# A change to a kernel

A Trainium2 kernel in raw Bass. Each change is traced through the code before it is run; then its result is given, and at the end why.

## The inputs

From the reference program:

~~~python
D_MODEL = 1024
BATCH = 1
SEQ = 1024
DEPTH = 1
DEC_BATCH = 8
DEC_SEQ = 16
PAST_LEN = 256
CHUNK = 64
HEAD_DIM = 64
ATTN_SCALE = HEAD_DIM ** -0.5
NEG_INF = -1e30
EPS = 1e-6
A_HEADS = 8
A_WIDTH = A_HEADS * HEAD_DIM
A_BACK_CHUNKS = 8
A_PAST = A_BACK_CHUNKS * CHUNK
A_BAND = (A_BACK_CHUNKS + 1) * CHUNK
REL_CLIP = 256
REL_SIZE = (CHUNK - 1) + REL_CLIP + 1
B_HEADS = 8
B_KV_HEADS = 2
B_GROUP = B_HEADS // B_KV_HEADS
B_WIDTH = B_HEADS * HEAD_DIM
B_KV_WIDTH = B_KV_HEADS * HEAD_DIM
B_WINDOW = 128
B_BACK_CHUNKS = B_WINDOW // CHUNK
B_PAST = B_BACK_CHUNKS * CHUNK
B_BAND = (B_BACK_CHUNKS + 1) * CHUNK
MIX_WIDTH = A_WIDTH + B_WIDTH
IN_WIDTH = 3 * A_WIDTH + B_WIDTH + 2 * B_KV_WIDTH
PEER_HEADS = 8
N_KEYS = 128
N_EXPERTS = N_KEYS * N_KEYS
PEER_TOPK = 16
D_KEY = 256
D_HALF = D_KEY // 2
PEER_BLOCK = 128
kernel_name = "hymba_chunk_band_swa_peer_stream_step"
_drawn_inputs = setup_inputs
def setup_inputs(seed: int = 0) -> dict:
    key = jax.random.key(seed)
    ks = jax.random.split(key, 20)
    f32 = jnp.float32
    la = min(A_PAST, PAST_LEN)
    lb = min(B_WINDOW, PAST_LEN)
    def nrm(k, shape, scale):
        return jax.random.normal(k, shape, f32) * scale
    return {
        "x_prompt": nrm(ks[0], (BATCH, SEQ, D_MODEL), 1.0),
        "x_sample": nrm(ks[1], (DEC_BATCH, DEC_SEQ, D_MODEL), 1.0),
        "cache_a_k": nrm(ks[2], (DEPTH, DEC_BATCH, la, A_HEADS, HEAD_DIM), 1.0),
        "cache_a_v": nrm(ks[3], (DEPTH, DEC_BATCH, la, A_HEADS, HEAD_DIM), 1.0),
        "cache_b_k": nrm(ks[4], (DEPTH, DEC_BATCH, lb, B_KV_HEADS, HEAD_DIM), 1.0),
        "cache_b_v": nrm(ks[5], (DEPTH, DEC_BATCH, lb, B_KV_HEADS, HEAD_DIM), 1.0),
        "norm1_g": 1.0 + nrm(ks[6], (DEPTH, D_MODEL), 0.02),
        "w_in": nrm(ks[7], (DEPTH, D_MODEL, IN_WIDTH), D_MODEL ** -0.5),
        "rel_bias": nrm(ks[8], (DEPTH, A_HEADS, REL_SIZE), 0.1),
        "sinks": nrm(ks[9], (DEPTH, B_HEADS), 0.5),
        "out_norm_a_g": 1.0 + nrm(ks[10], (DEPTH, A_WIDTH), 0.02),
        "out_norm_b_g": 1.0 + nrm(ks[11], (DEPTH, B_WIDTH), 0.02),
        "w_out": nrm(ks[12], (DEPTH, MIX_WIDTH, D_MODEL), MIX_WIDTH ** -0.5),
        "norm2_g": 1.0 + nrm(ks[13], (DEPTH, D_MODEL), 0.02),
        "w_query": nrm(ks[14], (DEPTH, D_MODEL, PEER_HEADS * D_KEY), D_MODEL ** -0.5),
        "sub_keys": nrm(ks[15], (DEPTH, PEER_HEADS, 2, N_KEYS, D_HALF), D_HALF ** -0.5),
        "expert_u": nrm(ks[16], (DEPTH, N_EXPERTS, D_MODEL), D_MODEL ** -0.5),
        "expert_v": nrm(ks[17], (DEPTH, N_EXPERTS, D_MODEL), PEER_HEADS ** -0.5),
        "norm_f_g": 1.0 + nrm(ks[18], (D_MODEL,), 0.02),
    }
def setup_inputs(seed=0):
    import zlib
    import numpy as np
    out = dict(_drawn_inputs(seed))
    spreads = {}
    factors = {'out_norm_a_g': 9.629, 'out_norm_b_g': 9.61, 'norm2_g': 8.95, 'norm_f_g': 8.414}
    for name, (base, spread) in spreads.items():
        noise = np.random.default_rng([zlib.crc32(name.encode()), seed]).standard_normal(out[name].shape)
        drawn = base * np.exp(spread * noise) if base else spread * noise
        out[name] = __import__('jax').numpy.asarray(drawn.astype(out[name].dtype))
    for name, factor in factors.items():
        out[name] = (out[name] * factor).astype(out[name].dtype)
    return out
~~~

## The kernel

This version passes the check below. Parts that the changes do not touch are left out, as marked.

~~~python
import concourse.bass as bass
from concourse import mybir
from concourse.alu_op_type import AluOpType as ALU
from contextlib import ExitStack
F32 = mybir.dt.float32
U32 = mybir.dt.uint32
BF16 = mybir.dt.bfloat16
ACT = mybir.ActivationFunctionType
AX_X = mybir.AxisListType.X
P = 128
D = 1024
KD = D // P
HD = 64
H = 8
AW = H * HD
NT_PROMPT = 8
NT = 9
W_IN = 3 * AW + AW + 4 * HD
A_BLK = 5
A_KEYS = A_BLK * P
B_KEYS = 2 * P
STREAMS = 8
FR = 16
CA = 256
CB = 128
EPS = 1e-6
SCALE = HD ** -0.5
NEG = -1e30
LOWEST = -3.0e38
NKEYS = 128
TOPK = 16
ROWS = [TOPK // (i + 1) for i in range(TOPK)]
CAND = sum(ROWS)
SLOTS = H * TOPK
RING = 10
FIRST_BLOCK = 4
QSP = 2
FOURS = SLOTS // 4
COLLECT_AT, SQUARES_AT, FINISH_AT = 0, 4, 5
STEP_LENGTH = {"halves": 4, "sums": 6, "best": 3, "experts": 6}
SELECTION = []
# ... lines 42 to 78 stand in the diff
slot, spent = 0, 0
for s in SELECTION:
    while slot < 7 and spent >= FIRST_SHARE[slot]:
        slot, spent = slot + 1, 0
    FIRST_AT[slot][spent >= FIRST_LEAD[slot]].append(s)
    spent += STEP_LENGTH[s[0]]
ARENA = 56000
V_RING, VB_RING = 6, 3
Z_IN = 3 * AW + P
BLOCKS = (0, 1, 3, 4, 2)
PIECES = range(5)
FILL = ((2, 4), (2, 4), (4, 2), (2, 4), (2, 2), (2, 2), (2, 2), (2, 2))
FILL_SAMPLE = ((2, 6), (2, 6), (2, 6), (2, 6), (2, 6), (0, 0), (0, 0), (0, 0))
def fill(t, m, behind):
    counts = FILL if t + 1 < NT_PROMPT else FILL_SAMPLE
    first = sum(sum(c) for c in counts[:m]) + (counts[m][0] if behind else 0)
    return [(i // KD, i % KD) for i in range(first, first + counts[m][behind])]
def ends(t, m, behind):
    return [k for k, j in fill(t, m, behind) if j == KD - 1]
OUT_ORDER = ((1, 0, 2), (1, 1, 3), (0, 0, 6), (0, 1, 7))
OUT_ORDER_SAMPLE = ((1, 0, 0), (1, 1, 1), (0, 0, 6), (0, 1, 7))
S_A, S_B = slice(0, CA + FR), slice(CA + 2 * FR, CA + 3 * FR + CB)
S_KEYS = S_B.stop
class Chain:
    def __init__(self, eng, sem):
# ... lines 104 to 108 left out
    def mark(self, ins):
        ins.then_inc(self.sem, 1)
        self.n += 1
# ... lines 112 to 117 left out
def invert_rms(dve, ch, r, squares, tmp, width):
    v, q = tmp[:, 0, :], tmp[:, 1, :]
    ch.mark(dve.tensor_scalar(v, squares, 1.0 / width, EPS, ALU.mult, ALU.add))
    ch.mark(dve.reciprocal(r, r))
    ch.settle()
    ch.mark(dve.tensor_tensor(q, r, r, ALU.mult))
    ch.settle()
    ch.mark(dve.tensor_tensor(q, q, v, ALU.mult))
    ch.settle()
    ch.mark(dve.tensor_scalar(q, q, -0.5, 1.5, ALU.mult, ALU.add))
    ch.settle()
    ch.mark(dve.tensor_tensor(r, r, q, ALU.mult))
    ch.settle()
def build(nc, ins, outs):
# ... lines 132 to 134 left out
    h_dram = nc.dram_tensor("h_scratch", (NT * P, D), F32, kind="Internal").ap()
    ctx = ExitStack()
    with ctx:
        def sem(name):
            return ctx.enter_context(nc.semaphore(name))
        PS = ctx.enter_context(nc.psum_tensor("PS", [P, 8, 512], F32))
        ident_t = ctx.enter_context(nc.sbuf_tensor("ident", [P, P], F32))
        ident = ident_t[:, :]
# ... lines 143 to 163 left out
        w_out_sb = carve(KD, D)
# ... lines 165 to 185 left out
        x_2 = carve(D)
# ... lines 187 to 208 left out
        x_sb = [carve(D), carve(D), x_2]
# ... lines 210 to 217 left out
        Q_FIRST, K_FIRST = 2, 3
# ... lines 219 to 286 left out
        uv = [arena_t[:, RING_AT + 2 * D * ((r + FIRST_BLOCK) % RING):][:, 0:2 * D] for r in range(RING)]
        assert STATE_AT == RING_AT + 2 * D * RING
        def carve_parts():
            return [carve(D // 2).bitcast(BF16) for _ in range(3)]
        top[0] = STATE_AT
        hb_1, hb_2 = carve(D), carve(D)
        parts_1 = carve_parts()
        top[0] += D // 2
        gf_bc = carve(D)
        expert_T1 = carve(SLOTS).bitcast(U32)
        gate_T1 = carve(SLOTS)
        a_dot = [carve(4) for _ in range(2)]
        a_gelu = [carve(4) for _ in range(2)]
        wz = [carve(4, 63) for _ in range(2)]
        assert top[0] <= ROWS_AT, (top[0], ROWS_AT)
        top[0] = ROWS_AT
        hb_0 = carve(D)
        s_sb = carve(8, P)
        x2 = carve(D)
        qT2 = carve(2 * QSP, P)
        s_left = carve(P)
        g2_bc = carve(D)
        x2T = carve(KD, P)
        x2T_flat = x2T.rearrange("p a b -> p (a b)")
        parts_0 = carve_parts()
        rank = carve(CAND)
        shared = carve(TOPK * CAND + 2 * H * CAND)
# ... lines 314 to 320 stand in the diff
        c_left = s_left[:, 0:CAND]
        fv = carve(H, TOPK)
        fi_u = carve(H, TOPK).bitcast(U32)
        fi = carve(H, TOPK)
        eidx = carve(SLOTS)
        gate = carve(SLOTS)
        expert_T = [carve(SLOTS).bitcast(U32), expert_T1]
        gate_T = [carve(SLOTS), gate_T1]
        gden = carve(H)
        pick = carve(P // 2).bitcast(BF16)
        ss2 = carve(2)
        rstd2 = carve(2)
        newton2 = carve(2, 1)
        hb = [hb_0, hb_1, hb_2]
        parts = [parts_0, parts_1]
        ACC, Q_BANK, K_BANK = 0, 6, 7
        g2_in = sem("g2_in")
        gf_in = sem("gf_in")
        h_in = [sem(f"h_in{p}") for p in range(3)]
        rank_ready = sem("rank_ready")
        zeros_ready = sem("zeros_ready")
        pick_ready = sem("pick_ready")
        ss2_ready = sem("ss2_ready")
        rms2_ready = sem("rms2_ready")
        x2_ready = sem("x2_ready")
        split_ready = sem("split_ready")
        x2T_psum = sem("x2T_psum")
# ... lines 348 to 351 left out
        key_ready = sem("key_ready")
# ... lines 353 to 357 left out
        turn_psum = sem("turn_psum")
        gate_T_ready = sem("gate_T_ready")
        routed = sem("routed")
# ... lines 361 to 374 left out
        with nc.Block() as block:
            @block.sync
            def _(sp):
# ... lines 378 to 428 left out
                for t in range(NT_PROMPT):
                    if t >= 4:
                        store_kv(t)
                    if t >= 1:
                        store_h(t - 1)
                        if t + 2 < NT:
                            rows = x_prompt[(t + 2) * P:(t + 3) * P, :] if t + 2 < NT_PROMPT else x_sample
                            sp.dma_start(x_sb[(t + 2) % 3], rows).then_inc(x_in[(t + 2) % 3], 16)
                    if t + 2 < NT:
# ... lines 438 to 444 left out
                sp.wait_ge(proj_psum, 5 * NT)
                sp.dma_start(g2_bc, g2[0:1, :].broadcast_to([P, D])).then_inc(g2_in, 16)
# ... lines 447 to 472 left out
                sp.dma_start(gf_bc, gf[0:1, :].broadcast_to([P, D])).then_inc(gf_in, 16)
                for t in range(NT):
                    if t >= 1:
                        store(t - 1)
                        if t + 2 < NT:
# ... lines 478 to 480 left out
                store(NT - 1)
                sp.wait_ge(y_stored, 16 * NT)
            @block.gpsimd
            def _(pool):
                ch = Chain(pool, pool_chain)
                ch.mark(pool.memset(ident, 0.0))
# ... lines 487 to 489 left out
                pool.affine_select(out=ident, in_=ident, compare_op=ALU.not_equal, fill=1.0, base=0,
# ... lines 491 to 507 left out
                for t in range(1, NT):
# ... lines 509 to 514 left out
                ch.mark(pool.memset(pick, 0.0))
                ch.settle()
                for i, z in enumerate(wz):
# ... lines 518 to 522 left out
                for t in range(NT):
                    pool.wait_ge(routed, t + 1)
                    for o in range(SLOTS):
# ... lines 526 to 528 left out
                        if n == 0:
                            pool.wait_ge(do_psum, STREAMS)
                            pool.wait_ge(ssq_psum, NT)
                        if n == RING - FIRST_BLOCK:
                            pool.wait_ge(wo_psum, 4 * NT)
                        if n >= RING and (n - RING) % 4 == 0:
                            pool.wait_ge(four_used, (n - RING) // 4 + 1)
                        pool.indirect_dma_start(
                            out=uv[r], out_offset=None, in_=experts,
                            in_offset=bass.IndirectOffsetOnAxis(ap=expert_T[t % 2][:, tok:tok + 1], axis=0))\
                            .then_inc(uv_in[r], 16)
            @block.scalar
            def _(act):
                def norm(t):
# ... lines 543 to 547 left out
                    act.activation(rstd[:, 0:1], ss[:, 0:1], ACT.Sqrt, bias=eps, scale=1.0 / D).then_inc(rms_ready, 1)
                def piece(t, k):
# ... lines 550 to 559 left out
                    elif c == 4:
                        act.activation(vb_ring[t % VB_RING], PS[:, UNIT, P:2 * P], ACT.Copy, scale=scale)
                        act.activation(z[:, 3 * AW:Z_IN], PS[:, UNIT, 0:P], ACT.Copy, scale=scale).then_inc(z_ready, 1)
                    else:
                        at = {0: 0, 1: AW, 3: 2 * AW}[c]
                        act.activation(z[:, at:at + AW], PS[:, UNIT, :], ACT.Copy, scale=scale).then_inc(z_ready, 1)
                def queries(t):
                    for i, (bank, half) in enumerate(((0, 0), (PT, 1))):
# ... lines 568 to 604 left out
                def stream(b):
                    for r in range(2):
                        s = sc_s[2 * (b % 2) + r]
                        for g, cols in enumerate((S_A, S_B)):
# ... lines 609 to 622 left out
                def stream_normalise(b):
                    q = b % 2
                    act.wait_ge(drcp_ready, b + 1)
                    for r in range(2):
                        for g, cols in enumerate((S_A, S_B)):
                            w, c = sc_s[2 * q + r][:, cols], 4 * q + 2 * g + r
                            act.activation(w, w, ACT.Copy, scale=rcp[:, c:c + 1]).then_inc(dp_ready, 1)
                def route(t, step, k=0):
                    p = t % 2
                    queries_in, keys_in = (Q_FIRST, K_FIRST) if t == 0 else (Q_BANK, K_BANK)
                    if step == "norm":
                        act.wait_ge(h_in[t % 3], 16 * (t // 3) + 16)
                        act.activation(x2 if t else x2T_flat, hb[t % 3], ACT.Square, accum_out=ss2[:, 0:1]).then_inc(ss2_ready, 1)
                        act.wait_ge(ss2_ready, t + 1)
                        act.activation(rstd2[:, 0:1], ss2[:, 0:1], ACT.Sqrt, bias=eps, scale=1.0 / D)\
                           .then_inc(rms2_ready, 1)
                    if step == "x2T":
                        act.wait_ge(x2T_psum, t + 1)
                        act.copy(x2T_flat, flat(PT if t == 0 else Q_BANK)).then_inc(x2T_ready, 1)
                    if step == "q":
                        act.wait_ge(q_psum, 4 * t + k + 1)
                        act.copy(qT2.rearrange("p a b -> p (a b)"), PS[:, queries_in, :]).then_inc(q_ready, 1)
                    if step == "keys":
                        act.wait_ge(key_psum, 4 * t + k + 1)
                        if t == 0 and k == 0:
                            act.wait_ge(h_stored, 16 * NT_PROMPT)
                        if 4 * t + k >= 2:
                            act.wait_ge(halves_done, 4 * t + k - 1)
                        at = 4 * (k % 2)
                        act.copy(s_sb[:, at:at + 4, :].rearrange("p a b -> p (a b)"), PS[:, keys_in, :])\
                           .then_inc(key_ready, 1)
                    if step == "gates":
                        act.wait_ge(g_shift, t + 1)
                        act.activation(gate, gate, ACT.Exp).then_inc(g_exp, 1)
                    if step == "turned":
                        act.wait_ge(turn_psum, 2 * t + 2)
                        act.copy(gate_T[p], PS[:, keys_in, 0:P]).then_inc(gate_T_ready, 1)
                        act.wait_ge(gate_T_ready, t + 1)
                def squares(t):
                    act.wait_ge(acc_free, t + 1)
                    act.wait_ge(split_ready, 3 * min(t + 3, NT))
                    act.wait_ge(x2T_psum, min(t + 3, NT))
                    act.activation(x2, hb[t % 3], ACT.Square, accum_out=ss2[:, 1:2]).then_inc(ssf_ready, 1)
                    act.wait_ge(ssf_ready, t + 1)
                    act.activation(rstd2[:, 1:2], ss2[:, 1:2], ACT.Sqrt, bias=eps, scale=1.0 / D)\
                       .then_inc(rmsf_ready, 1)
                act.wait_ge(ident_ready, 2)
                norm(0)
# ... lines 671 to 673 left out
                norm(1)
                for t in range(NT_PROMPT):
# ... lines 676 to 690 left out
                    if t + 1 == NT_PROMPT:
                        route(0, "norm")
                    out_rms(t)
                    if t + 2 < NT:
                        norm(t + 2)
                route(0, "x2T")
                stream(0)
                stream_normalise(0)
                route(0, "q", 0)
                for b in range(STREAMS):
                    if b + 1 < STREAMS:
                        stream(b + 1)
                    stream_turned(b)
                    if b < 4:
                        route(0, "keys", b)
                    if b + 1 < STREAMS:
                        stream_normalise(b + 1)
                    if b < 3:
                        route(0, "q", b + 1)
                output(NT_PROMPT, 0, OA)
                output(NT_PROMPT, 1, OB_SAMPLE)
                route(0, "gates")
                out_rms(NT_PROMPT)
                route(0, "turned")
# ... lines 715 to 729 stand in the diff
                        if n >= 2:
                            act.wait_ge(four_used, n - 1)
                        for g in range(4):
                            tok = 32 * g + f
                            act.activation(wz[n % 2][:, g, 31:32], a_gelu[n % 2][:, g:g + 1], ACT.Copy,
                                           scale=gate_T[t % 2][:, tok:tok + 1]).then_inc(wgt_ready, 1)
                squares(NT - 1)
            @block.vector
            def _(dve):
                ch = Chain(dve, dve_chain)
                def norm(t):
                    dve.wait_ge(rms_ready, t + 1)
                    if t:
                        dve.wait_ge(z_ready, 5 * t)
                    invert_rms(dve, ch, rstd[:, 0:1], ss[:, 0:1], newton[:, :, 0:1], D)
                    dve.sem_inc(rstd_ready, 1)
                def keys(t):
                    slot = slice(t * P, (t + 1) * P)
                    k_to = k_all[:, :, slot] if t < NT_PROMPT else k_new
                    dve.wait_ge(qkT_psum, 4 * t + 2)
                    dve.tensor_copy(k_to, PS[:, 1, :].rearrange("p (a b) -> p a b", a=4)).then_inc(kT_ready, 1)
                    dve.wait_ge(qkT_psum, 4 * t + 4)
                    dve.tensor_copy(kb_all[:, slot] if t < NT_PROMPT else kb_new, PS[:, SSQ, 0:P]).then_inc(kT_ready, 1)
                def out_rms(t):
# ... lines 754 to 788 left out
                def normalise(t, m):
                    w, pair = width(t, m), slice(2 * m, 2 * m + 2)
                    dve.wait_ge(e_ready, 2 * (8 * t + m) + 2)
                    if m >= 4:
                        dve.wait_ge(es_ready, 4 * t + m - 3)
                        ch.mark(dve.tensor_tensor(den[:, pair], den[:, pair], es[:, 2 * m - 8:2 * m - 6], ALU.add))
                        ch.settle()
                    ch.mark(dve.reciprocal(rcp[:, pair], den[:, pair]))
# ... lines 797 to 800 left out
                def stream(b):
# ... lines 802 to 805 left out
                    for r in range(2):
                        for g, (cols, floor) in enumerate(((S_A, LOWEST), (S_B, sink_sb[:, H + r:H + r + 1]))):
# ... lines 808 to 816 left out
                def stream_reciprocals(b):
# ... lines 818 to 820 left out
                    ch.mark(dve.tensor_tensor(den[:, 4 * q + 2:4 * q + 4], den[:, 4 * q + 2:4 * q + 4], es[:, 2 * q:2 * q + 2],
# ... lines 822 to 824 left out
                def dot(t, o):
# ... lines 826 to 829 left out
                    if n >= 8 and n % 4 == 0:
                        dve.wait_ge(gelu_ready, n // 4 - 1)
                    dve.tensor_tensor_reduce(uv[r][:, 0:D], uv[r][:, 0:D], xb(n), 1.0, 0.0, ALU.mult, ALU.add,
                                             a_dot[(n // 4) % 2][:, n % 4:n % 4 + 1]).then_inc(dots_ready, 1)
                def top16(values, left, src, idx):
                    ch.mark(dve.max(values[:, 0:8], src))
                    ch.settle()
                    ch.mark(dve.match_replace(left, values[:, 0:8], src, LOWEST))
                    ch.mark(dve.max_index(idx[:, 0:8], values[:, 0:8], src))
                    ch.settle()
                    ch.mark(dve.max(values[:, 8:16], left))
                    ch.settle()
                    ch.mark(dve.max_index(idx[:, 8:16], values[:, 8:16], left))
                def route(t, step, k=0, h=0):
                    p = t % 2
                    hs = slice(QSP * k, QSP * (k + 1))
                    if step == "norm":
                        if t == 0:
                            dve.wait_ge(g2_in, 16)
                            dve.wait_ge(qkT_psum, 4 * NT)
                            dve.wait_ge(kv_stored, 16 * 14)
                        dve.wait_ge(rms2_ready, t + 1)
                        invert_rms(dve, ch, rstd2[:, 0:1], ss2[:, 0:1], newton2, D)
                        dve.scalar_tensor_tensor(out=x2, in0=hb[t % 3], scalar=rstd2[:, 0:1], in1=g2_bc,
# ... lines 854 to 867 stand in the diff
                            dve.wait_ge(key_ready, 4 * t + k + 1)
                            ch.pass_on()
                        top16(sv[:, l, :], s_left, s_sb[:, 4 * (k % 2) + h, :], si_u[:, l, :])
                        ch.settle()
                        if h == 3:
                            dve.sem_inc(halves_done, 1)
                    if step == "sums":
                        ch.mark(dve.tensor_copy(si[:, 4 * k:4 * k + 4, :], si_u[:, 4 * k:4 * k + 4, :]))
                        ch.settle()
                        si4 = si.rearrange("p (h two) k -> p h two k", two=2)
                        sv4 = sv.rearrange("p (h two) k -> p h two k", two=2)
                        ch.mark(dve.tensor_scalar(si4[:, hs, 0, :], si4[:, hs, 0, :], float(NKEYS), None, ALU.mult))
                        ch.settle()
                        at = 0
                        for i, w in enumerate(ROWS):
                            if w == 1 and i and ROWS[i - 1] == 1:
                                continue
                            m = ROWS.count(1) if w == 1 else 1
                            for dst, v4 in ((cand, sv4), (expert_of, si4)):
                                if w == 1:
                                    a = v4[:, hs, 0, i:i + m]
                                    b = v4[:, hs, 1, 0:1].broadcast_to([P, QSP, m])
                                else:
                                    a = v4[:, hs, 0, i:i + 1].broadcast_to([P, QSP, w])
                                    b = v4[:, hs, 1, 0:w]
                                ch.mark(dve.tensor_tensor(dst[:, hs, at:at + w * m], a, b, ALU.add))
                            at += w * m
                        assert at == CAND
                        ch.settle()
                    if step == "best":
# ... lines 898 to 900 left out
                    if step == "experts":
                        l = QSP * k + h
                        ch.mark(dve.tensor_copy(fi[:, l, :], fi_u[:, l, :]))
                        ch.settle()
                        ch.mark(dve.tensor_tensor(onehot, rank.unsqueeze(1).broadcast_to([P, TOPK, CAND]),
                                                  fi[:, l, :].unsqueeze(2).broadcast_to([P, TOPK, CAND]), ALU.is_equal))
                        ch.settle()
                        ch.mark(dve.tensor_tensor(onehot, onehot,
                                                  expert_of[:, l, :].unsqueeze(1).broadcast_to([P, TOPK, CAND]), ALU.mult))
                        ch.settle()
                        dve.tensor_reduce(eidx[:, TOPK * l:TOPK * (l + 1)], onehot, AX_X, ALU.add)\
                           .then_inc(eidx_ready, 1)
                        dve.wait_ge(eidx_ready, H * t + l + 1)
                    if step == "shift":
                        dve.tensor_tensor(gate.rearrange("p (h k) -> p h k", h=H), fv,
                                          fv[:, :, 0:1].broadcast_to([P, H, TOPK]), ALU.subtract).then_inc(g_shift, 1)
                    if step == "gates":
                        g3 = gate.rearrange("p (h k) -> p h k", h=H)
                        dve.wait_ge(g_exp, t + 1)
                        ch.mark(dve.tensor_reduce(gden, g3, AX_X, ALU.add))
                        ch.settle()
                        ch.mark(dve.reciprocal(gden, gden))
                        ch.settle()
                        dve.tensor_tensor(g3, g3, gden.unsqueeze(2).broadcast_to([P, H, TOPK]), ALU.mult)\
# ... lines 925 to 932 stand in the diff
                       .then_inc(acc_free, 1)
                def finish(t):
                    dve.wait_ge(rmsf_ready, t + 1)
                    if t == 0:
                        dve.wait_ge(gf_in, 16)
                    invert_rms(dve, ch, rstd2[:, 1:2], ss2[:, 1:2], newton2, D)
                    ch.restart()
                    dve.scalar_tensor_tensor(out=hb[t % 3], in0=hb[t % 3], scalar=rstd2[:, 1:2], in1=gf_bc,
                                             op0=ALU.mult, op1=ALU.mult).then_inc(y_ready, 1)
                norm(0)
                keys(0)
                norm(1)
                dve.wait_ge(const_in, 16 * 5)
                dve.wait_ge(masks, 4)
                for t in range(NT_PROMPT):
                    if t:
                        residual(t - 1, 2)
                    reduce(t, 0)
                    if t:
                        residual(t - 1, 3)
                    for m in range(8):
                        normalise(t, m)
                        if m < 7:
                            reduce(t, m + 1)
# ... lines 957 to 961 left out
                    keys(t + 1)
                    out_rms(t)
                    if t + 1 == NT_PROMPT:
                        route(0, "norm")
                    residual(t, 0)
                    residual(t, 1)
                    if t + 2 < NT:
                        norm(t + 2)
# ... lines 970 to 975 left out
                route(0, "split_high")
                route(0, "split_low")
                dve.wait_ge(rank_ready, 1)
                for b in range(STREAMS):
                    if b + 1 < STREAMS:
                        stream(b + 1)
                    for step, *k in FIRST_AT[b][0]:
                        route(0, step, *k)
                    if b + 1 < STREAMS:
                        stream_reciprocals(b + 1)
                    for step, *k in FIRST_AT[b][1]:
                        route(0, step, *k)
                route(0, "shift")
                out_rms(NT_PROMPT)
                route(0, "turned")
                route(0, "gates")
                for i in range(4):
                    residual(NT_PROMPT, i)
                for t in range(NT):
                    for f in range(FOURS):
                        n = t * FOURS + f
                        for i in range(4):
                            dot(t, 4 * f + i)
                            if t and f == COLLECT_AT and i == 1:
# ... lines 1000 to 1011 stand in the diff
            def _(pe):
                def tr(bank, k, src):
                    return pe.transpose(PS[:, bank, k * P:(k + 1) * P], src, ident)
                def project(t, k, j):
                    c = BLOCKS[k]
                    if t == 0:
                        if j % 4 == 0:
                            pe.wait_ge(w_in_in[c][j // 4], 16)
                    if j == 0:
                        if k:
                            pe.wait_ge(z_ready, 5 * t + k)
                        else:
                            pe.wait_ge(xT_ready, t + 1)
                            if t >= 2:
                                pe.wait_ge(h_ready, 4 * (t - 1))
                                pe.wait_ge(z_ready, 5 * t)
                    w = min(512, W_IN - 512 * c)
                    mm = pe.matmul(PS[:, UNIT, 0:w], xT[:, j, :], w_in_sb[:, j, 512 * c:512 * c + w],
                                   start=(j == 0), stop=(j == KD - 1))
                    if j == KD - 1:
                        mm.then_inc(proj_psum, 1)
                def turn_qk(t):
                    pe.wait_ge(z_ready, 5 * t + 4)
                    if t:
# ... lines 1036 to 1052 left out
                def scores(t, m):
# ... lines 1054 to 1062 left out
                    for at in range(0, w, 4 * P):
                        n = min(w - at, 4 * P)
                        for h in range(2):
                            rows = slice(64 * h, 64 * h + 64)
                            keys = k_all[rows, m, k0 + at:k0 + at + n] if m < 4 else kb_all[rows, k0:k0 + n]
                            bank = 2 * h + at // (4 * P) if m < 4 else h
                            mm = pe.matmul(PS[:, bank, 0:n], qT[rows, m * P:(m + 1) * P], keys, start=True, stop=True)
# ... lines 1070 to 1139 left out
                def stream_turn(b):
# ... lines 1141 to 1144 left out
                    for r in range(2):
                        pe.wait_ge(dp_ready, 4 * b + 2 * r + 2)
                        s = sc_s[2 * (b % 2) + r]
                        for i, c0 in enumerate((0, P, CA + 3 * FR)):
                            tr(PT + r, i, s[:, c0:c0 + P])
                        pe.transpose(PS[0:48, PT + r, 3 * P:4 * P], s[:, CA:CA + 48], ident).then_inc(dpT_psum, 1)
                def stream_values(b):
# ... lines 1152 to 1156 left out
                    for j in range(4):
                        at = slice(j * P + b * FR, j * P + b * FR + FR)
                        for i in range(3):
                            for r in range(2):
# ... lines 1161 to 1163 left out
                                pe.matmul(PS[64 * r:64 * r + 64, OA, at], v, w, start=(i == 0), stop=(i == 2))
# ... lines 1165 to 1173 left out
                def spread_x(n):
                    t, o = n // SLOTS, n % SLOTS
                    if t >= NT:
                        return
                    if n == 0:
                        pe.wait_ge(routed, 1)
                        pe.wait_ge(gate_T_ready, 1)
                        pe.wait_ge(sso_ready, NT)
                    if o == 0:
                        pe.wait_ge(split_ready, 3 * t + 3)
# ... lines 1184 to 1186 left out
                    for c in range(2):
                        for k in range(3):
                            mm = pe.matmul(PS[:, 2 + 2 * (n % 2) + c, :], pick[:, tok:tok + 1].broadcast_to([P, P]),
                                           parts[t % 2][k][:, 512 * c:512 * c + 512], start=(k == 0), stop=(k == 2))
                    mm.then_inc(xb_ready, 1)
                def weigh_experts(n, c):
                    t, f = n // FOURS, n % FOURS
                    if c == 0:
                        pe.wait_ge(wgt_ready, 4 * n + 4)
                        if f == 0 and t:
                            pe.wait_ge(acc_free, t)
                        if n == 0:
                            pe.wait_ge(h_ready, 4 * NT)
                    for g in range(4):
                        r = (4 * n + g) % RING
                        mm = pe.matmul(PS[32 * g:32 * g + 32, ACC + c, :], wz[n % 2][:, g, 31 - f:63 - f],
                                       uv[r][:, D + 512 * c:D + 512 * c + 512], start=(f == 0), stop=(f == FOURS - 1))
                    if c == 1:
                        mm.then_inc(four_used, 1)
                def route(t, step, k=0, l=0):
                    queries_in, keys_in = (Q_FIRST, K_FIRST) if t == 0 else (Q_BANK, K_BANK)
                    if step == "x2T":
                        pe.wait_ge(x2_ready, t + 1)
                        bank = Q_BANK
                        if t == 0:
                            bank = PT
# ... lines 1213 to 1221 stand in the diff
                    if step == "q":
                        if t == 0 and l == 0:
                            pe.wait_ge(w_query_in[k], 16)
                            if k == 0:
                                pe.wait_ge(h_ready, 4 * NT_PROMPT - 2)
                        if l == 0 and k == 0:
                            pe.wait_ge(x2T_ready, t + 1)
                        if l == 0 and k:
                            pe.wait_ge(q_ready, 4 * t + k)
                        c = (4 * k + l) * P
                        for j in range(KD):
                            mm = pe.matmul(PS[:, queries_in, l * P:(l + 1) * P], w_query_sb[:, j, c:c + P], x2T[:, j, :],
                                           start=(j == 0), stop=(j == KD - 1))
                        if l == 3:
                            mm.then_inc(q_psum, 1)
                    if step == "keys":
                        pe.wait_ge(q_ready, 4 * t + k + 1)
                        if t == 0 and k == 0:
# ... lines 1240 to 1252 stand in the diff
                pe.wait_ge(ident_ready, 2)
                for k in PIECES:
                    for j in range(KD):
                        project(0, k, j)
                turn_qk(0)
                scores(0, 0)
                for t in range(NT_PROMPT):
                    for m in range(8):
                        if m < 7:
                            scores(t, m + 1)
                        for k, j in fill(t, m, 0):
                            project(t + 1, k, j)
                        if m:
                            weigh(t, m - 1)
                        turn(t, m)
                        for k, j in fill(t, m, 1):
                            project(t + 1, k, j)
                        if has_own(t, m):
                            turn_own(t, m)
                    weigh(t, 7)
                    pe.wait_ge(masks, 4)
                    turn_qk(t + 1)
                    for i in range(3):
                        out_project(t, i)
                        if t + 1 == NT_PROMPT and i == 1:
                            route(0, "x2T")
# ... lines 1279 to 1283 left out
                for l in range(4):
                    route(0, "q", 0, l)
                for b in range(STREAMS):
# ... lines 1287 to 1289 left out
                        stream_values(b - 1)
                    stream_turn(b)
                    if b < 4:
                        route(0, "keys", b)
                    if b < 3:
                        for l in range(4):
                            route(0, "q", b + 1, l)
                stream_values(STREAMS - 1)
                out_squares(NT_PROMPT)
                out_project(NT_PROMPT, 0)
                route(0, "turn_experts")
                out_project(NT_PROMPT, 1)
                out_project(NT_PROMPT, 2)
                out_project(NT_PROMPT, 3)
                route(0, "turn_gates")
                pe.wait_ge(pick_ready, 1)
                spread_x(0)
                spread_x(1)
                for t in range(NT):
                    for f in range(FOURS):
                        n = t * FOURS + f
                        spread_x(4 * n + 2)
                        spread_x(4 * n + 3)
                        spread_x(4 * n + 4)
# ... lines 1314 to 1325 stand in the diff
    import concourse.bacc as bacc
    from concourse import mybir as mb
    from concourse.bass_utils import run_bass_kernel_spmd as run
    def turned_b(a):
        return a.reshape(2, 4, 64, *a.shape[1:]).swapaxes(0, 1).reshape(a.shape)
    rel = np.asarray(rel_bias)[0]
    dist = 512 + np.arange(128)[:, None] - np.arange(640)[None, :]
    bias_a = rel[:, np.clip(dist, -63, 256) + 63].transpose(1, 0, 2)
    slope = 2.0 ** -np.arange(1, 9, dtype=np.float32)
    q, c = np.arange(128)[:, None], np.arange(256)[None, :]
    outside = (c // 64 < q // 64) | (c // 64 > q // 64 + 2)
    bias_b = np.where(outside[:, None, :], np.float32(-1e30),
                      -slope[None, :, None] * np.abs(128 + q - c).astype(np.float32)[:, None, :]).astype(np.float32)
    frame = np.arange(16)[:, None]
    rel_s = rel[:, np.clip(256 + frame - np.arange(272)[None, :], -63, 256) + 63]
    alibi_s = -slope[:, None, None] * np.abs(128 + frame - np.arange(144)[None, :]).astype(np.float32)[None]
    bias_s = np.zeros((4, 32, 2, 432), np.float32)
    sink_rows = np.zeros((4, 32, 2), np.float32)
    for j in range(4):
        for r in range(2):
            bias_s[j, :16, r, 0:272] = rel_s[2 * j + r]
            bias_s[j, :16, r, 288:304] = alibi_s[4 * r + j][:, 128:144]
            bias_s[j, :16, r, 304:432] = alibi_s[4 * r + j][:, 0:128]
            sink_rows[j, :16, r] = np.asarray(sinks)[0, 4 * r + j]
# ... lines 1350 to 1377 left out
    for name, a in arrays.items():
        a = np.ascontiguousarray(a)
        sent[f"in_{name}"] = a
        ins.append(nc.dram_tensor(f"in_{name}", a.shape, mb.dt.from_np(a.dtype), kind="ExternalInput").ap())
    shapes = [(1024, 1024), (128, 1024), (512, 512), (512, 512), (128, 128), (128, 128),
              (128, 512), (128, 512), (128, 128), (128, 128)]
    outs = [nc.dram_tensor(f"out_{i}", s, mb.dt.float32, kind="ExternalOutput").ap() for i, s in enumerate(shapes)]
# ... lines 1385 to 1388 left out
    return tuple(np.asarray(r[f"out_{i}"]).reshape(s) for i, s in enumerate(final))
~~~

## The check

Each version is built for the chip and then run in the instruction-level simulator with its race detector on. The run must end, and the outputs must be finite and agree with the reference within bounds. A version can fail by a data race, a semaphore race, a deadlock, NaN or inf, wrong values, a read of memory that it has not written, or a refusal by the build. The simulator fills memory that was never written with NaN and refuses most reads of bytes that still belong to an earlier tile.

## Change 1, to the kernel above

~~~diff
--- before.py
+++ after.py
@@ -42,37 +42,40 @@
 for k in range(4):
     SELECTION += [("halves", k, l) for l in range(4)]
     SELECTION += [("sums", k), ("best", k, 0), ("experts", k, 0), ("best", k, 1), ("experts", k, 1)]
-def schedule(q_at, select_at, select_fours):
-    pe, act, dve = {}, {}, {}
-    for i, at in enumerate(q_at):
-        pe.setdefault(at, []).append(("q", i // 4, i % 4))
+PE_AT, ACT_AT, DVE_AT = {}, {}, {}
+def at(table, four, t, *step):
+    table.setdefault(four, []).append((t, *step))
+def schedule(t, norm, x2T, q_at, select, select_fours, last):
+    zero = (t - 1) * FOURS
+    at(ACT_AT, zero + norm, t, "norm")
+    at(DVE_AT, zero + norm, t, "norm")
+    at(PE_AT, zero + x2T, t, "x2T")
+    at(ACT_AT, zero + x2T + 1, t, "x2T")
+    high, low = (1, 1) if t == 1 else (0, 1)
+    at(DVE_AT, zero + high, t, "split_high")
+    at(DVE_AT, zero + low, t, "split_low")
+    for i, four in enumerate(q_at):
+        at(PE_AT, zero + four, t, "q", i // 4, i % 4)
         if i % 4 == 3:
-            pe.setdefault(at + 1, []).append(("keys", i // 4))
-            act.setdefault(at + 1, []).append(("q", i // 4))
-            act.setdefault(at + 2, []).append(("keys", i // 4))
+            wait = 2 if t > 2 and i == 3 else 0
+            at(ACT_AT, zero + four + 1, t, "q", i // 4)
+            at(PE_AT, zero + four + 1 + wait, t, "keys", i // 4)
+            at(ACT_AT, zero + four + 2 + wait, t, "keys", i // 4)
     length, spent = sum(STEP_LENGTH[s[0]] for s in SELECTION), 0
     for s in SELECTION:
-        dve.setdefault(select_at + spent * select_fours // length, []).append(s)
+        at(DVE_AT, zero + select + spent * select_fours // length, t, *s)
         spent += STEP_LENGTH[s[0]]
-    last = select_at + select_fours
-    dve[last - 1].append(("shift",))
-    act.setdefault(last, []).append(("gates",))
-    dve[last] = [("gates",)]
-    pe.setdefault(last + 1, []).extend([("turn_experts",), ("turn_gates",)])
-    act.setdefault(last + 2, []).append(("turned",))
-    dve[last + 2] = [("turned",)]
-    return pe, act, dve
-PE_AT, ACT_AT, DVE_AT = {}, {}, {}
-PE_AT[False], ACT_AT[False], DVE_AT[False] = schedule([-1] + [f for f in range(19) if f % 5 != 3], 4, 21)
-del PE_AT[False][-1]
-DVE_AT[False][0], DVE_AT[False][1] = [("split_high",)], [("split_low",)]
-PE_AT[True], ACT_AT[True], DVE_AT[True] = schedule([2 + 5 * (i // 4) + i % 4 // 2 for i in range(16)], 5, 21)
-PE_AT[True][1] = [("x2T",)]
-ACT_AT[True][0], ACT_AT[True][2] = [("norm",)], [("x2T",)]
-DVE_AT[True][0], DVE_AT[True][1] = [("norm",)], [("split_high",), ("split_low",)]
-PE_EARLY = {30: [("x2T",)], 31: [("q", 0, 0)]}
-ACT_EARLY = {29: [("norm",)], 31: [("x2T",)]}
-DVE_EARLY = {29: [("norm",)]}
+    at(DVE_AT, zero + last, t, "shift")
+    at(ACT_AT, zero + last + 1, t, "gates")
+    at(DVE_AT, zero + last + 1, t, "gates")
+    at(PE_AT, zero + last + 2, t, "turn_experts")
+    at(PE_AT, zero + last + 2, t, "turn_gates")
+    at(ACT_AT, zero + last + 3, t, "turned")
+    at(DVE_AT, zero + last + 3, t, "turned")
+schedule(1, 0, 1, [2 + 5 * (i // 4) + i % 4 // 2 for i in range(16)], 5, 21, 25)
+schedule(2, -3, -2, [-1] + [f for f in range(19) if f % 5 != 3], 4, 21, 24)
+for t in range(3, NT):
+    schedule(t, -13, -11, [four + l for four in (-10, -2, 4, 11) for l in range(4)], -3, 29, 25)
 FIRST_SHARE = (20, 26, 26, 10, 10, 10, 10, 48)
 FIRST_LEAD = (0, 6, 6, 6, 6, 6, 6, 0)
 FIRST_AT = {b: ([], []) for b in range(8)}
@@ -314,7 +317,6 @@
         onehot = shared[:, 0:TOPK * CAND].rearrange("p (a b) -> p a b", b=CAND)
         cand = shared[:, TOPK * CAND:(TOPK + H) * CAND].rearrange("p (a b) -> p a b", b=CAND)
         expert_of = shared[:, (TOPK + H) * CAND:].rearrange("p (a b) -> p a b", b=CAND)
-        left = shared[:, 0:D]
         sv = carve(16, TOPK)
         si_u = carve(16, TOPK).bitcast(U32)
         si = carve(16, TOPK)
@@ -715,15 +717,11 @@
                 act.wait_ge(zeros_ready, 2)
                 for t in range(NT):
                     for f in range(FOURS):
-                        if t + 1 < NT:
-                            for step, *k in ACT_AT[t == 0].get(f, ()):
-                                route(t + 1, step, *k)
-                        if t + 2 < NT:
-                            for step, *k in ACT_EARLY.get(f, ()):
-                                route(t + 2, step, *k)
+                        n = t * FOURS + f
+                        for step in ACT_AT.get(n, ()):
+                            route(*step)
                         if t and f == SQUARES_AT:
                             squares(t - 1)
-                        n = t * FOURS + f
                         act.wait_ge(dots_ready, 4 * n + 4)
                         act.activation(a_gelu[n % 2], a_dot[n % 2], ACT.Gelu).then_inc(gelu_ready, 1)
                         act.wait_ge(gelu_ready, n + 1)
@@ -854,14 +852,15 @@
                                                  op0=ALU.mult, op1=ALU.mult).then_inc(x2_ready, 1)
                     if step == "split_high":
                         dve.wait_ge(x2_ready, t + 1)
+                        dve.wait_ge(x2T_psum, t + 1)
                         dve.tensor_copy(parts[p][0], x2).then_inc(split_ready, 1)
                         dve.wait_ge(split_ready, 3 * t + 1)
-                        ch.mark(dve.tensor_tensor(left, x2, parts[p][0], ALU.subtract))
+                        ch.mark(dve.tensor_tensor(x2, x2, parts[p][0], ALU.subtract))
                     if step == "split_low":
                         ch.settle()
-                        dve.tensor_copy(parts[p][1], left).then_inc(split_ready, 1)
+                        dve.tensor_copy(parts[p][1], x2).then_inc(split_ready, 1)
                         dve.wait_ge(split_ready, 3 * t + 2)
-                        dve.tensor_tensor(parts[p][2], left, parts[p][1], ALU.subtract).then_inc(split_ready, 1)
+                        dve.tensor_tensor(parts[p][2], x2, parts[p][1], ALU.subtract).then_inc(split_ready, 1)
                     if step == "halves":
                         l = 4 * k + h
                         if h == 0:
@@ -925,8 +924,8 @@
                            .then_inc(gate_ready, 1)
                         ch.restart()
                     if step == "turned":
-                        dve.wait_ge(turn_psum, 2 * t + 1)
-                        dve.tensor_copy(expert_T[p], PS[:, Q_FIRST if t == 0 else Q_BANK, 0:P]).then_inc(routed, 1)
+                        dve.wait_ge(turn_psum, 2 * t + (2 if t else 1))
+                        dve.tensor_copy(expert_T[p], PS[:, K_BANK, P:2 * P] if t else PS[:, Q_FIRST, 0:P]).then_inc(routed, 1)
                 def collect(t):
                     dve.wait_ge(four_used, FOURS * (t + 1))
                     dve.tensor_tensor(hb[t % 3], PS[:, ACC:ACC + 2, :].rearrange("p a b -> p (a b)"), hb[t % 3], ALU.add)\
@@ -1000,12 +999,8 @@
                                 collect(t - 1)
                             if t and f == FINISH_AT and i == 0:
                                 finish(t - 1)
-                        if t + 1 < NT:
-                            for step, *k in DVE_AT[t == 0].get(f, ()):
-                                route(t + 1, step, *k)
-                        if t + 2 < NT:
-                            for step, *k in DVE_EARLY.get(f, ()):
-                                route(t + 2, step, *k)
+                        for step in DVE_AT.get(n, ()):
+                            route(*step)
                 collect(NT - 1)
                 finish(NT - 1)
             @block.tensor
@@ -1213,9 +1208,11 @@
                             pe.wait_ge(qT_ready, 2 * NT)
                             pe.wait_ge(kT_ready, 2 * NT)
                             pe.wait_ge(sso_ready, NT_PROMPT)
-                        if t:
+                        elif t < 3:
                             pe.wait_ge(routed, t)
                             pe.wait_ge(gate_T_ready, t)
+                        else:
+                            pe.wait_ge(key_ready, 4 * t)
                         for j in range(KD):
                             mm = tr(bank + j // 4, j % 4, x2[:, j * P:(j + 1) * P])
                         mm.then_inc(x2T_psum, 1)
@@ -1240,13 +1237,16 @@
                             pe.wait_ge(subk_in, 16)
                         if k:
                             pe.wait_ge(key_ready, 4 * t + k)
+                        elif t >= 3:
+                            pe.wait_ge(routed, t)
+                            pe.wait_ge(gate_T_ready, t)
                         for l in range(4):
                             mm = pe.matmul(PS[:, keys_in, l * P:(l + 1) * P], qT2[:, l, :], subk_sb[:, 4 * k + l, :],
                                            start=True, stop=True)
                         mm.then_inc(key_psum, 1)
                     if step == "turn_experts":
                         pe.wait_ge(eidx_ready, H * t + H)
-                        pe.transpose(PS[:, queries_in, 0:P], eidx, ident).then_inc(turn_psum, 1)
+                        pe.transpose(PS[:, K_BANK, P:2 * P] if t else PS[:, Q_FIRST, 0:P], eidx, ident).then_inc(turn_psum, 1)
                     if step == "turn_gates":
                         pe.wait_ge(gate_ready, t + 1)
                         pe.transpose(PS[:, keys_in, 0:P], gate, ident).then_inc(turn_psum, 1)
@@ -1314,12 +1314,8 @@
                         spread_x(4 * n + 5)
                         weigh_experts(n, 0)
                         weigh_experts(n, 1)
-                        if t + 1 < NT:
-                            for step, *k in PE_AT[t == 0].get(f, ()):
-                                route(t + 1, step, *k)
-                        if t + 2 < NT:
-                            for step, *k in PE_EARLY.get(f, ()):
-                                route(t + 2, step, *k)
+                        for step in PE_AT.get(n, ()):
+                            route(*step)
 def kernel(x_prompt, x_sample, cache_a_k, cache_a_v, cache_b_k, cache_b_v, norm1_g, w_in, rel_bias, sinks,
            out_norm_a_g, out_norm_b_g, w_out, norm2_g, w_query, sub_keys, expert_u, expert_v, norm_f_g):
     import numpy as np
~~~

### Trace

1. Hunks in order.
- Schedule tables: keyed by absolute four `n`, filled by `schedule(t, ...)` for tiles 1, 2 and 3..8.
- `left` is removed from `shared`.
- ACT loop: steps come from `ACT_AT.get(n)`.
- DVE splits: extra wait on `x2T_psum`; the remainder is now stored in `x2`.
- DVE "turned": for t>0 it reads `PS[:, K_BANK, P:2*P]` after `turn_psum` 2t+2.
- DVE loop: steps come from `DVE_AT`.
- PE "x2T": tiles 1 and 2 wait on `routed` and `gate_T_ready`; later tiles wait on `key_ready` 4t.
- PE "keys": for k=0, t>=3, waits on `routed` and `gate_T_ready`.
- PE "turn_experts": writes K_BANK columns 128..255 for t>0.
- PE loop: steps come from `PE_AT`.

2. Tables, tile 3 (zero=64). Norm is at 51 and PE x2T at 53, with the ACT copy at 54. The q steps are at 54..57, 62..65, 68..71 and 75..78. `wait` is 2 only for i==3, so k=0 has ACT q at 58, PE keys at 60 and ACT keys at 61. Its k=3 has q end 78, ACT q 79, PE keys 79, ACT keys 80. Selection totals 160 units. Halves k=0..3 start at -3, 4, 11 and 18 relative to zero, and ACT copies the keys at -3, 3, 9 and 16. ACT steps open a four and DVE steps close it, so each `key_ready` is available. The last experts step is at -3 + 154*29//160 = 24, and shift is at 25. Tiles 1 and 2 put experts and shift in one list at 25 and 24, with shift appended later. Order holds.

3. Deadlock at the new split wait? For tile 1, DVE at n=1 has done dots 4..7, then waits `x2T_psum` 2. PE at n=1 spreads slots 6..9, weighs four 1, then transposes. ACT needs only those dots for its weights. The slot wait in `spread_x` is in lines 1184 to 1186, which are left out; two pairs of banks reused by `n % 2` need dot 7 at most, already issued. Tile 0: PE x2T comes after out_project i==1 and does not depend on the split. Tiles 2 and up transpose before n=zero. No cycle shows.

4. Is `x2` intact from norm to split? Tile 3 writes it at 51, PE reads at 53, and the split is at 64 and 65. `squares(1)` at n=68 waits `split_ready` 3*4=12, which is tile 3's third increment. `squares(0)` was at 36, before 51. Middle tile 5: norm at 115, split at 128 and 129, `squares(3)` at 132 waits 18, which is 3*5+3. Tile 8: norm 211, splits 224 and 225, and `squares(6)` at 228 waits 27. The lifetimes are disjoint.

5. Can ACT's next Square overwrite `x2` under the last split read? For tiles 3 on, the `squares` wait covers it. For tile 1, ACT has passed `g_shift` 1, issued by DVE after the split. For tile 2, ACT at 29 has passed `dots_ready` from later DVE work. This rests on in-order completion on DVE; the PSUM page calls the Vector queue strict FIFO, and `vb_ring` already depends on the same property through the following `z_ready`. The in-place subtraction waits `split_ready` 3t+1 first, and `split_low` opens with `ch.settle()`. Both operands are in SBUF and in the same partitions. Ordered.

6. Are `parts[t%2]` free at split time? At n=32(t-1) DVE has consumed dots of tile t-1, so PE has finished spreading tile t-2. They are free.

7. x2T fills banks 6 and 7. For tile 3, tile 2's last q is at 49, its keys at 50, and ACT copies them at 51. PE at 53 waits `key_ready` 12, four per tile for tiles 0..2. ACT's q copy precedes its keys copy, so bank 6 is free as well. For tile 4, tile 3's last copy is at 80 and x2T is at 85. SBUF `x2T` is overwritten only after `x2T_psum`, which follows all older q matmuls. The early x2T is covered.

8. Turning of tile 2 at PE n=58 writes bank 7 after tile 3's x2T. PE waited `x2T_ready` 4 before q at 54, so ACT has left bank 7. Tile 2's keys reads are covered through `eidx_ready`, whose halves waited `key_ready`. Tile 3's q k=0 stays in bank 6. DVE and ACT "turned" are at 59. PE keys(3,0) at 60 waits `routed` 3 and `gate_T_ready` 3, exactly tiles 0..2. For later tiles turn is at zero-5, turned at zero-4, and keys(t,0) at zero-4 after both waits. PE writes never overlap those reads.

9. DVE and ACT reading bank 7 together? After `turn_psum` 2t+2, ACT reads columns 0:P and DVE reads P:2P of the same bank and quadrants. Neither waits on the other. Previously the expert turn was in Q_BANK. The PSUM page says two reads in one bank and quadrant also collide on silicon. No bytes are written, so a plain memory race does not arise. ACT issues at the start of the four while DVE first does four dots of 1024 elements, so the ACT read would normally be finished. That is timing, not a semaphore; whether the detector counts read against read is not shown. This stays open.

10. Does DVE's read collide with PE's gate transpose? The wait rises from 2t+1 to 2t+2, so both PE writes are complete. That pair is closed.

11. Selection state. Tile t-1's experts end at zero-8 (tile 2: 56), gates at zero-6, and tile t's halves start at zero-3. `sv`, `si`, `cand` and `eidx` are not shared live. `s_sb`: ACT keys k waits `halves_done` 4t+k-1. For k=1 that is all of tile t-1, and for k=2 it is halves k=0, finished at zero-1. `qT2` is rewritten for k=1 only after `q_psum` 4t+2, issued after keys(t,0). `gate_T` and `expert_T` alternate by parity against tiles already consumed. Sound.

12. Does `h_in` arrive for the earlier norm? Tile t's norm is at loop t-2, f=19. Its load follows `store(t-3)`, fed by `finish(t-3)` at f=5 of the same loop. The inner lines of `store` are left out, but the printed order gives no cycle. `newton2` is used by norm at 19 and finish at 5, both on DVE. `ch.restart()` falls at f=5 and at the gates step, never between split high and low.

13. Names. `at` is global only for table building; inside the routes it is a local assignment. `route(*step)` matches all three signatures. Removing `left` leaves no printed use. The steps formerly in EARLY tables are all placed: 8 tiles, each with norm, x2T, 16 q steps, 4 keys and the turns.

14. Weighing. Counts, lifetimes and waits close on every traced tile. The riskiest new write is keys(t,0) into bank 7 over the turned experts, closed by `pe.wait_ge(routed, t)` and `pe.wait_ge(gate_T_ready, t)`. The single open risk is the unordered ACT and DVE read pair in bank 7, which would show as a bank conflict if reads are counted. The forecast is a pass, with that reservation.

Verdict before the run: it passes the check (chance of passing: 68 in 100).

### Result

The version failed with a data race.

~~~text
PsumBankConflict: PSUM bank conflict (core 0): DVE READ(PS) and the earlier Activation READ(PS) both use PSUM bank 7, partitions 0-31, and nothing orders them: the earlier instruction is Activation instruction #709 and engine DVE is only synchronized with Activation instructions through #708.
Prior Instruction I-5566 : ACT TensorCopy wait:S[turn_psum]>=4 out=[dt.float32@arena_set+44160:[[56000, 128], [1, 128]]] in=[dt.float32@PS_set+3584:[[4096, 128], [1, 128]]]  update:S[gate_T_ready]++1
Current Instruction I-10620 : DVE TensorCopy wait:S[turn_psum]>=4 out=[dt.uint32@arena_set+44032:[[56000, 128], [1, 128]]] in=[dt.float32@PS_set+3712:[[4096, 128], [1, 128]]]  update:S[routed]++1
~~~

## Trying a fix

Step 9 found this: DVE #10620 (`expert_T[p]`) and Activation #5566 (`gate_T[p]`) wait only for `turn_psum` 4, then read bank 7. A repair can order the reads; a DVE wait on `gate_T_ready`, which #5566 increments, keeps the new bank. Tile 0 uses separate banks.

~~~diff
--- before.py
+++ after.py
@@ -926,4 +926,6 @@
                     if step == "turned":
                         dve.wait_ge(turn_psum, 2 * t + (2 if t else 1))
+                        if t:
+                            dve.wait_ge(gate_T_ready, t + 1)
                         dve.tensor_copy(expert_T[p], PS[:, K_BANK, P:2 * P] if t else PS[:, Q_FIRST, 0:P]).then_inc(routed, 1)
                 def collect(t):
~~~

`gate_T_ready` reaches t + 1 only when the Activation copy is complete, so the DVE read of bank 7 follows it for tiles 1 to 8. Activation takes its "turned" step before that four's `dots_ready` wait, so no cycle appears. Activation waits for each increment itself before the next, so the count is safe. The later bank 7 writes wait for `routed`. A hidden fault in left-out lines, or around the longer life of `x2`, remains the main risk. Chance of passing: 85 in 100.

The patched version passed the check.

The run confirms that ordering DVE's copy behind ACT's clears the conflict; the patched version was not run on a chip. It cures the fault by serialising the two reads; the bank move stays. For tiles 1 to 8 the `turn_psum` wait above the new line is now redundant. ACT could instead wait for `routed` t + 1 before its copy, which no run tested.

## Why change 1 failed

The deciding rule is in the Trainium skill's PSUM page: two engines may not be in one bank and quadrant together, reads included and columns irrelevant. Before the change the experts were turned into `Q_BANK`, so the two readers used banks 6 and 7. On a chip an overlap raises `PSUM_COLLISION` and mostly returns wrong data, here gates or expert indices; whether these copies would overlap is a matter of timing.

The trace in hindsight. Step 9 reached the exact pair, then left it open with "whether the detector counts read against read is not shown" and an estimate that ACT "would normally be finished". The check orders by semaphores, and the PSUM page, which the step itself cited, counts read against read. The dots that DVE does first make its copy later in time only. Step 14 then forecast a pass over the unclosed pair.

Step 5 has one false detail: `vb_ring` is written by ACT, so its reliance on the following `z_ready` supports nothing about DVE. The conclusion that `x2` is ordered still holds. The counts in steps 2, 4 and 8 hold on a recount. Step 11 puts the gates of tile t-1 at zero-6, but for tile 2 they are at four 57, which is zero-7 for tile 3; its conclusion is unaffected.

To carry over. When a change moves a PSUM result into a bank and quadrant that another engine also reads or writes, look for a semaphore, or a chain of them, that puts one engine's access after the other's, even where both only read. A shared wait on the producer orders neither reader against the other, and disjoint columns do not help.
